# A change to a kernel

A Trainium2 kernel in raw Bass. Each change is traced through the code before it is run; then its result is given, and at the end why.

## The inputs

From the reference program:

~~~python
D_MODEL = 1024
BATCH = 1
SEQ = 256
DEPTH = 1
ROPE_THETA = 500000.0
EPS = 1e-6
Q_BLOCK = 128
A_HEADS = 8
A_KV_HEADS = 2
A_HEAD_DIM = 64
A_ROT_DIM = A_HEAD_DIM // 4
IDX_HEADS = 8
IDX_DIM = 64
IDX_ROT_DIM = IDX_DIM // 4
INDEX_TOPK_MAX = 256
B_HEADS = 8
B_Q_RANK = 256
B_KV_RANK = 128
B_NOPE_DIM = 64
B_ROPE_DIM = 32
B_V_DIM = 64
D_FF = 2816
CONV_WIDTH = 3
A_Q_W = A_HEADS * A_HEAD_DIM
A_KV_W = A_KV_HEADS * A_HEAD_DIM
IDX_Q_W = IDX_HEADS * IDX_DIM
B_OUT_W = B_HEADS * B_V_DIM
IN_SPLITS = [A_Q_W, A_KV_W, A_KV_W, IDX_Q_W, IDX_DIM, IDX_HEADS,
             B_Q_RANK, B_KV_RANK, B_ROPE_DIM, D_MODEL, D_MODEL]
IN_PROJ_W = int(sum(IN_SPLITS))
IN_OFFSETS = [int(o) for o in np.cumsum(IN_SPLITS)[:-1]]
DEPTH_2 = 2
N_MIXERS = 2
N_A_LAYERS = (DEPTH_2 + 1) // 2
N_B_LAYERS = DEPTH_2 // 2
HGRN_EXPAND = 128
HGRN_HEADS = D_MODEL // HGRN_EXPAND
HGRN_FDIM = HGRN_HEADS * HGRN_EXPAND
HGRN_IDIM = D_MODEL // HGRN_HEADS
HGRN_CHUNK = 64
ATTN_HEADS = 8
def setup_inputs(seed=0):
    out = dict(first_inputs(seed))
    for name, value in second_inputs(seed + 1).items():
        if name != "x":
            out[name + "_2"] = value
    return out
def setup_inputs(seed=0):
    import zlib
    import numpy as np
    out = dict(_drawn_inputs(seed))
    spreads = {}
    factors = {'idx_k_norm_g': 3.418,
     'q_a_norm_g': 8.0,
     'kv_a_norm_g': 8.0,
     'norm_ffn_g': 3.147,
     'conv_b': 5.811,
     'norm_mix_2': 3.91,
     'norm_ffn_2': 3.038,
     'hgrn_lb_logits_2': 6.549,
     'hgrn_out_norm_2': 4.887,
     'final_norm_2': 2.829}
    for name, (base, spread) in spreads.items():
        noise = np.random.default_rng([zlib.crc32(name.encode()), seed]).standard_normal(out[name].shape)
        drawn = base * np.exp(spread * noise) if base else spread * noise
        out[name] = __import__('jax').numpy.asarray(drawn.astype(out[name].dtype))
    for name, factor in factors.items():
        out[name] = (out[name] * factor).astype(out[name].dtype)
    return out
~~~

## The kernel

This version passes the check below. Parts that the changes do not touch are left out, as marked.

~~~python
import math
from contextlib import ExitStack
import concourse.bass as bass
import numpy as np
from concourse import mybir
F32 = mybir.dt.float32
F32R = mybir.dt.float32r
I32 = mybir.dt.int32
ALU = mybir.AluOpType
ACT = mybir.ActivationFunctionType
AX_X = mybir.AxisListType.X
P = 128
S = 256
TT = S // P
D = 1024
DC = D // P
NF = 2816
PAIRS = NF // 256
HEADS = 8
# ... lines 20 to 23 left out
MOBA_SCALE = 128 ** -0.5
EPS = 1e-6
# ... lines 26 to 42 left out
NEAR = 32
# ... lines 44 to 63 left out
def plan_granules():
    g, at = [], {}
    def mark(name):
        at[name] = len(g)
# ... lines 68 to 133 left out
    return g, at
def build(nc, a, out):
    granules, G = plan_granules()
# ... lines 137 to 142 stand in the diff
            return ctx.enter_context(nc.sbuf_tensor(name, shape, dt))
        raw = sb("raw", [P, RING, GW])
        w_hi = sb("w_hi", [P, RING, GW], F32R)
        w_lo = sb("w_lo", [P, RING, GW], F32R)
        x_both = sb("x_both", [P, DC, 2, S], F32R)
        x_hi, x_lo = x_both[:, :, 0, :], x_both[:, :, 1, :]
        hid_hi = sb("hid_hi", [P, 4, S], F32R)
        hid_lo = sb("hid_lo", [P, 4, S], F32R)
# ... lines 151 to 155 left out
        stat = sb("stat", [P, 196])
# ... lines 157 to 159 left out
        ps = ctx.enter_context(nc.psum_tensor("ps", [P, 8, 512], F32))
# ... lines 161 to 197 left out
        scaled = region(6144, TT, D)
        squared = region(8192, TT, D)
# ... lines 200 to 211 left out
        qm_T = region(0, HEADS, S)
        km_T = region(2048, HEADS, S)
# ... lines 214 to 217 left out
        ssq = stat[:, 0:18]
        var = stat[:, 18:36]
        rstd = stat[:, 36:54]
# ... lines 221 to 233 left out
        ssq_half, var_half = stat[:, 160:178], stat[:, 178:196]
# ... lines 235 to 238 left out
        names = """small_in mix_in first_in second_in first_hi first_lo gate_scale first_x taps_in pos_in posrow_in const_in shapes_in gain_in table_in masks_in final_in final2_in bias_out bias_in out_done
# ... lines 240 to 242 left out
            row_ready half_turned half_hi half_lo grow_in last_gate og_part og_scaled f_half f_sum q_half q_sum
            proj_copied gate_copied ssq6_ready var6_ready rstd6_ready c_scaled idx_ready qk_ready kr_ready
            group_done group_copied uq_part dots_done relu_done relu_used qb_copied qb_ready kv_copied v_copied
            scores_done neg_ready exp_done prob_ready probT_done probT_copied pv_done o_copied
            ohi_ready olo_ready
# ... lines 248 to 254 stand in the diff
        block = ctx.enter_context(nc.Block())
        def granule_views(n):
            name, layer, k0, kc, c0, cols = granules[n]
            dst = raw[:, n % RING, 0:kc * cols].rearrange("p (c n) -> p c n", c=kc)
            return dst, cols
        def turned(k, t, half):
            return (0 if k in (1, 4) else 4) + 2 * half + t
        EARLY_BANKS = (4, 6)
        early = ps[:, 4:8:2, :]
        def step(k, t, half):
            return 4 * (k - 1) + 2 * t + half + 1
# ... lines 266 to 272 left out
        def half_row(half):
            return slice(512 * half, 512 * half + 512)
        def f32(ap):
            return ap.bitcast(F32)
# ... lines 277 to 284 left out
        def _(sp):
            def load(n, i=None, step=None):
# ... lines 287 to 291 left out
                if i is None:
                    src = w[k0 * P:(k0 + kc) * P, c0:c0 + cols]
                elif step == "columns":
                    src = w[k0 * P:(k0 + kc) * P, bass.ds(sp.snap(i * 512 + c0), cols)]
                else:
                    src = w[bass.ds(sp.snap(i * 512 + k0 * P), kc * P), c0:c0 + cols]
# ... lines 298 to 341 left out
        def _(pool):
            then = Chain(pool, s["pool_step"])
            def power(src, dst, ready, n, signal):
                w = src.shape[1]
                pool.wait_ge(ready, n)
                pool.tensor_tensor(dst, src, minus_half[:, 0:w], ALU.pow).then_inc(signal, 1)
# ... lines 348 to 388 left out
            pool.wait_ge(s["pv_done"], 16)
            gain(2, a["norm_ffn_g"][0])
            inverse_rms(1)
# ... lines 392 to 406 stand in the diff
                pool.wait_ge(s["ssq_ready"], 6 + 2 * t)
                pool.tensor_tensor(h[:, t, :], scaled[:, t, :], rstd[:, 4 + t:5 + t].broadcast_to((P, D)), ALU.mult).then_inc(s["h_final"], 1)
            pool.memset(near.rearrange("p a b -> p (a b)"), 0.0)
            pool.memset(pairs.rearrange("p a b c -> p (a b c)"), 0.0).then_inc(s["pairs_zero"], 1)
            pool.wait_ge(s["row_ready"], step(3, 1, 1))
# ... lines 412 to 416 left out
            pool.wait_ge(s["row_ready"], step(5, 1, 1))
            gain(6, a["norm_mix_2"][1])
            pool.wait_ge(s["bias_out"], 16)
            for r in range(0, P, COPIES):
                pool.wait_ge(s["products_done"], G["ffn1"] + 3 + 3 * (r // COPIES))
# ... lines 422 to 424 left out
            pool.wait_ge(s["row_ready"], step(6, 1, 1))
# ... lines 426 to 429 left out
        def _(act):
            then = Chain(act, s["act_step"])
            def hi(n, i=None):
                more, turns = (0, 0) if i is None else (6 * i, 32 * i)
                _, _, _, kc, _, cols = granules[n]
                act.wait_ge(raw_in[n % RING], turns + 16 * (n // RING + 1))
                if n >= RING:
                    act.wait_ge(s["products_done"], more + (n - RING + 1))
                act.activation(w_hi[:, n % RING, 0:kc * cols], raw[:, n % RING, 0:kc * cols], ACT.Copy).then_inc(s["hi_ready"], 1)
# ... lines 439 to 441 left out
            def first_operand_hi(c0, c1):
                for c in range(c0, c1):
                    if c % 2 == 0:
                        act.wait_ge(s["xt_done"], c // 2 + 1)
                    act.activation(x_hi[:, c, :], ps[:, c // 2, 256 * (c % 2):256 * (c % 2) + 256], ACT.Copy,
                                   scale=vcol[:, 0, V_MIX1 + c:V_MIX1 + c + 1]).then_inc(s["xhi_ready"], 1)
# ... lines 448 to 451 left out
            def square(m, t, c):
                base, columns = ADDED[m]
                act.wait_ge(s["h_added"], base + ((2 if c == 0 else 3 + t) if columns else 2 * t + c + 1))
                col = 2 * m + t
                acc = (ssq if c else ssq_half)[:, col:col + 1]
                act.activation(xn[:, t, half_row(c)], h[:, t, half_row(c)], ACT.Square, accum_out=acc).then_inc(
                    s["ssq_ready" if c else "half_ready"], 1)
            def units(first, count, psum_scores, copy_o, extra):
                def exps(u):
                    act.wait_ge(s["neg_ready"], u + 1)
                    for j in range(2):
                        src, dst = psum_scores(u, j)
                        ins = act.activation(dst, src, ACT.Exp, scale=-1.0,
                                             bias=neg_max[:, 2 * (u % 2) + j:2 * (u % 2) + j + 1],
                                             accum_out=row_sum[:, 2 * (u % 2) + j:2 * (u % 2) + j + 1])
                    ins.then_inc(s["exp_done"], 1)
                def output(u):
                    act.wait_ge(s["pv_done"], u + 1)
                    copy_o(u)
                def turned_probs(u):
                    act.wait_ge(s["probT_done"], u + 1)
                    n, dst = prob_T_of(u)
                    act.activation(dst, ps[:, u % 2, 0:n], ACT.Copy).then_inc(s["probT_copied"], 1)
                if first == 0:
                    exps(0)
                    exps(1)
                    copy_gate(0, G["gate0"] + 1, 6)
                    for u in range(0, count, 2):
                        extra(u)
                        if u >= 2:
                            output(u - 2)
                        if u + 2 < count:
                            exps(u + 2)
                        if u >= 2:
                            output(u - 1)
                        turned_probs(u)
                        if u + 2 < count:
                            exps(u + 3)
                        turned_probs(u + 1)
                        extra(u + 1)
                    output(count - 2)
                    output(count - 1)
                    return
                for u in range(first, first + count):
                    if u + 1 < first + count:
                        exps(u + 1)
                    if u > first:
                        output(u - 1)
                    turned_probs(u)
                    extra(u)
                output(first + count - 1)
# ... lines 503 to 761 left out
                    post(10, n0 + 28, n0 + 31)
            def hi_next(n, i=None):
                if n < G["end"]:
# ... lines 765 to 786 stand in the diff
            act.dma_start(masks, a["pair_masks"]).then_inc(s["masks_in"], 16)
            for j in range(4):
                act.wait_ge(s["products_done"], nf + j + 1)
                act.activation(K[:, 2 * j:2 * j + 2, :], fq_sums(j)[:, :, S:2 * S], ACT.Copy).then_inc(s["f_half"], 1)
                hi(nf + 3 + j)
                act.wait_ge(s["f_sum"], j + 1)
                act.activation(K[:, 2 * j:2 * j + 2, :], K[:, 2 * j:2 * j + 2, :], ACT.Sigmoid).then_inc(s["f_sig"], 1)
            for j in range(4):
                act.wait_ge(s["products_done"], nf + 5 + j)
                act.activation(Q[:, 2 * j:2 * j + 2, :], fq_sums(4 + j)[:, :, S:2 * S], ACT.Copy).then_inc(s["q_half"], 1)
# ... lines 797 to 801 left out
            def copy_block(b):
                bank = 4 + 2 * (b % 2)
                act.wait_ge(s["products_done"], nf + 8 + 2 * b + 2)
                c = 512 * (b % 2)
                dst = (inp if b < 2 else ogate)[:, :, c:c + 512]
                act.activation(dst, ps[:, bank:bank + 2, :], ACT.Copy if b < 2 else ACT.Sigmoid).then_inc(
                    s["inp_copied"] if b < 2 else s["og_copied"], 1)
            def copy_gate_tile(t):
                act.wait_ge(s["og_part"] if t == 0 else s["products_done"], 1 if t == 0 else nf + 16)
                act.activation(ogate[:, t, 512:D], ps[:, 6 + t, :], ACT.Sigmoid).then_inc(s["og_copied"], 1)
# ... lines 812 to 818 left out
            def copy_corner(level, s0, n):
                act.wait_ge(s["pairs_done"], level + 1)
                src = ps[s0:s0 + n, 2:3, :] if n == NEAR else ps[s0:s0 + n, 0:2, :]
# ... lines 822 to 838 left out
            act.activation(pairs_x, ps[:, 4:6, :].rearrange("p a (b c) -> p (a b) c", c=P), ACT.Copy).then_inc(s["cross_copied"], 1)
            def square_out(t):
                act.wait_ge(s["o_done"], t + 1)
                for c in range(2):
                    acc = (ssq if c else ssq_half)[:, 8 + t:9 + t]
                    act.activation(xn[:, t, half_row(c)], ps[:, t + 2 * c, :], ACT.Square, accum_out=acc).then_inc(
# ... lines 845 to 851 left out
            hi(nh + 10)
            operand_hi(4, 1, 0)
            operand_hi(4, 1, 1)
            hi(nh + 11)
            border(5, 5, G["ffn1"])
# ... lines 857 to 867 stand in the diff
                    act.activation(v_m[:, :, 0:512], ps[:, 0:2, :], ACT.Copy).then_inc(s["mv_copied"], 1)
                    return
                for t in range(TT):
                    act.wait_ge(s["mv_part"] if t == 0 else s["products_done"], 1 if t == 0 else nm + 12)
                    act.activation(v_m[:, t, 512:D], ps[:, 6 + t, :], ACT.Copy).then_inc(s["mv_copied"], 1)
# ... lines 873 to 875 left out
            def first_exps(u):
                act.wait_ge(s["neg_ready"], u + 1)
                for j in range(2):
                    src, dst = scores2(u, j)
                    ins = act.activation(dst, src, ACT.Exp, scale=-1.0, bias=neg_max[:, j:j + 1], accum_out=row_sum[:, j:j + 1])
                ins.then_inc(s["exp_done"], 1)
            def copy_o2(u):
                t, j = (u - 16) % 2, (u - 16) // 2
                dst = (hid_hi if j < 2 else x_hi)[:, 2 * j:2 * j + 2, P * t:P * t + P]
                act.activation(dst,
                               ps[:, 4 + u % 2, 0:256].rearrange("p (a b) -> p a b", a=2), ACT.Copy).then_inc(s["mo_hi"], 1)
# ... lines 887 to 905 stand in the diff
            border(7, 7, G["ffn2"])
            ffn(G["ffn2"], 2)
            def scale_half(t):
                act.wait_ge(s["rstd_ready"], 17 + t)
                act.wait_ge(s["half_scaled"], t + 1)
                act.activation(h[:, t, 0:512], scaled[:, t, 0:512], ACT.Copy, scale=rstd[:, 16 + t:17 + t]).then_inc(s["out_a"], 1)
            for t in range(TT):
                act.wait_ge(s["last_added"], 2 * t + 2)
                act.activation(xn[:, t, 0:512], h[:, t, 0:512], ACT.Square, accum_out=ssq_half[:, t:t + 1]).then_inc(s["half_ready"], 1)
                act.wait_ge(s["last_added"], 2 * t + 3)
                if t == 1:
                    act.activation(xn[:, 1, 512:768], h[:, 1, 512:768], ACT.Square, accum_out=ssq_third).then_inc(s["half_ready"], 1)
                    act.wait_ge(s["last_added"], 6)
                    act.activation(xn[:, 1, 768:D], h[:, 1, 768:D], ACT.Square, accum_out=ssq[:, 17:18]).then_inc(s["ssq_ready"], 1)
                else:
                    act.activation(xn[:, 0, 512:D], h[:, 0, 512:D], ACT.Square, accum_out=ssq[:, 16:17]).then_inc(s["ssq_ready"], 1)
# ... lines 922 to 926 left out
        def _(dve):
            then = Chain(dve, s["dve_step"])
            def lo(n, i=None):
                _, _, _, kc, _, cols = granules[n]
                sl = slice(0, kc * cols)
                dve.wait_ge(s["hi_ready"], (n + 1) if i is None else 6 * i + (n + 1))
                dve.tensor_tensor(w_lo[:, n % RING, sl], raw[:, n % RING, sl], f32(w_hi[:, n % RING, sl]), ALU.subtract).then_inc(s["lo_ready"], 1)
            def lo_of(*ns):
                for n in ns:
                    lo(n)
# ... lines 937 to 945 left out
            def operand_lo(k, t, half, scale=1.0):
                dve.wait_ge(s["half_hi"], step(k, t, half))
                at = (slice(None), slice(4 * half, 4 * half + 4), slice(P * t, P * t + P))
                dve.scalar_tensor_tensor(x_lo[at], ps[:, turned(k, t, half), :].rearrange("p (a b) -> p a b", a=4), scale,
                                         f32(x_hi[at]), ALU.mult, ALU.subtract).then_inc(s["half_lo"], 1)
# ... lines 951 to 953 left out
                dve.tensor_scalar(var[:, c:c + 1], ssq[:, c:c + 1], 1.0 / D, EPS, ALU.mult, ALU.add).then_inc(s["var_ready"], 1)
# ... lines 955 to 969 left out
            def add(t, c, bank):
                hv = h[:, t, half_row(c)]
                return dve.tensor_tensor(hv, ps[:, bank, :], hv, ALU.add).then_inc(s["h_added"], 1)
            def add_columns(n0, bank):
                dve.wait_ge(s["products_done"], n0 + 2)
                dve.tensor_tensor(h[:, :, 0:512], ps[:, bank:bank + 2, :], h[:, :, 0:512], ALU.add).then_inc(s["h_added"], 2)
# ... lines 976 to 994 left out
            def down_ready(n_last, parts, t, c):
                if t == 0:
                    dve.wait_ge(s["part_done" if c else "column_done"], parts if c else 1 if parts == 4 else 2)
                elif c == 0:
                    dve.wait_ge(s["part_done"], parts + 1)
                else:
                    dve.wait_ge(s["products_done"], n_last + 1)
# ... lines 1002 to 1156 left out
            def units(first, count, hidden, after):
                def probs(u):
                    c = 2 * (u % 2)
                    dve.wait_ge(s["exp_done"], u + 1)
                    then(dve.reciprocal(row_inv[:, c:c + 2], row_sum[:, c:c + 2]))
                    for j in range(2):
                        if u < 16:
                            p = prob[:, u % 2, j, :]
                        else:
                            p = probm[:, u % 2, j, 0:(P if (u - 16) % 2 == 0 else S)]
                        ins = dve.tensor_scalar(p, p, row_inv[:, c + j:c + j + 1], None, ALU.mult)
                    ins.then_inc(s["prob_ready"], 1)
                if first == 0:
                    maxima(0)
                    maxima(1)
                    largest()
                    probs(0)
                    probs(1)
                    largest()
                    for u in range(0, count, 2):
                        if u + 2 < count:
                            maxima(u + 2)
                            maxima(u + 3)
                            probs(u + 2)
                        if u >= 2:
                            after(u - 2)
                        if u + 2 < count:
                            probs(u + 3)
                        if u >= 2:
                            after(u - 1)
                        hidden(u)
                    return
                for u in range(first, first + count):
                    probs(u)
                    after(u)
                    if u + 1 < first + count:
                        maxima(u + 1)
                    hidden(u)
# ... lines 1195 to 1287 left out
            def ffn(n0, f):
# ... lines 1289 to 1362 left out
                if f == 0:
                    hidden(9)
                    take(10, 0)
                    post_lo(9)
                    conv_taps(10, 0)
                    take(10, 1)
# ... lines 1369 to 1376 stand in the diff
                if n < G["end"]:
# ... lines 1378 to 1401 stand in the diff
                for half in range(2):
# ... lines 1403 to 1415 stand in the diff
                operand_lo(3, 1, half)
            dve.wait_ge(s["lo_ready"], nf + 1)
            lo_of(nf + 1, nf + 2)
            def sum_halves(dst, j, ready, signal):
                dve.wait_ge(s[ready], j + 1)
# ... lines 1421 to 1447 left out
            at = 0
# ... lines 1449 to 1498 left out
            dve.wait_ge(s["rstd_ready"], 9)
# ... lines 1500 to 1506 left out
            dve.wait_ge(s["rstd_ready"], 10)
# ... lines 1508 to 1514 left out
            operand_lo(4, 1, 1)
            lo(nh + 11)
            no = G["hout"]
            add_columns(no, 4)
            border(5, 5, G["ffn1"], out_adds(no, 6, 6))
# ... lines 1520 to 1526 stand in the diff
                dve.wait_ge(s["mo_hi"], u - 15)
                dst = slice(P * t, P * t + P)
                hi_part, lo_part = (hid_hi, hid_lo) if j < 2 else (x_hi, x_lo)
# ... lines 1530 to 1538 stand in the diff
            def mout_adds(t):
                for c in range(2):
                    dve.wait_ge(s["part_done"] if t == 0 else s["products_done"], 9 + c if t == 0 else no + 3 + c)
# ... lines 1542 to 1544 left out
            def add_last(t, c, part=None):
                if (t, c) == (1, 1) and part is None:
                    dve.wait_ge(s["products_done"], G["end"] - 1)
                elif part == 1:
                    dve.wait_ge(s["products_done"], G["end"])
# ... lines 1550 to 1555 left out
            def half_variances(t):
                dve.wait_ge(s["half_ready"], HALVES[8] + t + 1)
                then(dve.tensor_scalar(var_half[:, t:t + 1], ssq_half[:, t:t + 1], 1.0 / D, EPS, ALU.mult, ALU.add))
            def last_variance(t):
                dve.wait_ge(s["ssq_ready"], 17 + t)
                dve.scalar_tensor_tensor(var[:, 16 + t:17 + t], ssq[:, 16 + t:17 + t], 1.0 / D, var_half[:, t:t + 1],
                                         ALU.mult, ALU.add).then_inc(s["var_ready"], 1)
            def scale_by_gain(t):
                dve.wait_ge(s["last_added"], (2, 4)[t])
                dve.tensor_tensor(scaled[:, t, 0:512], h[:, t, 0:512], g_final[:, 0:512], ALU.mult).then_inc(s["half_scaled"], 1)
# ... lines 1566 to 1588 left out
        def _(pe):
            parts = ((x_hi, w_hi), (x_hi, w_lo), (x_lo, w_hi))
            hid_parts = ((hid_hi, w_hi), (hid_hi, w_lo), (hid_lo, w_hi))
            def split_ready(n, i=None):
                pe.wait_ge(s["lo_ready"], (n + 1) if i is None else 6 * i + (n + 1))
            def token_product(n, chunks, bank, first, last, ops=parts, i=None, ready=None, part=None, by_tile=False, closes=False):
# ... lines 1595 to 1614 left out
                if part != 0:
                    ins.then_inc(s["products_done"], 1)
            def token_tile(n, t, chunks, bank, first, last, ops=parts, ready=None, signals=(), between={}, by_column=False):
# ... lines 1618 to 1620 left out
                order = [(kk, c) for c in range(wide) for kk in range(kc)] if by_column else [(kk, c) for kk in range(kc) for c in range(wide)]
                for at, (kk, c) in enumerate(order):
                    for turn in between.get(at, ()):
                        turn_half(*turn)
                    if ready and c == 0:
# ... lines 1626 to 1631 stand in the diff
                        ins.then_inc(s["part_done"], 1)
# ... lines 1633 to 1648 stand in the diff
                    out = ps[:, bank + f, :].rearrange("p (a b) -> p a b", a=2)
                    for k in range(DC):
                        pe.matmul(out, w_hi[:, n % RING, 256 * k + P * f:256 * k + P * f + P], x_both[:, k, :, :],
                                  start=(k == 0), stop=False)
            def joined_low(n, bank, i=None):
                split_ready(n, i)
                for f in range(2):
                    for k in range(DC):
                        ins = pe.matmul(ps[:, bank + f, 0:S], w_lo[:, n % RING, 256 * k + P * f:256 * k + P * f + P], x_hi[:, k, :],
                                        start=False, stop=(k == DC - 1))
                ins.then_inc(s["products_done"], 1)
# ... lines 1660 to 1671 stand in the diff
                                  start=(k == 0 and t == 0), stop=False)
            def feature_low(n, banks):
                split_ready(n)
# ... lines 1675 to 1678 left out
                ins.then_inc(s["products_done"], 1)
            def stage_by_feature(n, k_turn, free=None, turns_after=2):
                ready = operand_ready(k_turn)
                banks = ((0, 1), (2, 3), EARLY_BANKS)
                for g in range(3):
                    if g == turns_after:
                        for half in range(2):
# ... lines 1686 to 1695 stand in the diff
            def keep_busy(bank, count, operand):
                for _ in range(count):
                    pe.matmul(ps[:, bank, 0:P], operand, operand, start=True, stop=True)
# ... lines 1699 to 1709 left out
            def turn_half(k, t, half):
                pe.wait_ge(s["row_ready"], step(k, t, half))
                for c in range(4):
                    ins = pe.transpose(ps[:, turned(k, t, half), P * c:P * c + P], xn[:, t, 512 * half + P * c:512 * half + P * c + P], ident)
                ins.then_inc(s["half_turned"], 1)
            def operand_ready(k):
                def ready(t, c):
                    if c % 4 == 0:
                        pe.wait_ge(s["half_lo"], step(k, t, c // 4))
# ... lines 1719 to 1938 left out
            for t in range(TT):
                for c in range(2):
                    token_tile(ba + c, t, 0, 2 * c, True, True, signals=(3,) if t == 0 else (),
                               between={2: [(1, 0, c)]} if t == 1 else {},
                               ready=out_ready if c == 0 else None)
            def out_product(n0, bank0, bank1, k, early, late):
                ready = operand_ready(k)
# ... lines 1946 to 1957 left out
            def ffn(n0, f, k_turn):
                def up(p, n, i=None):
                    twice = 0 if i is None else 4 * i
                    for half in range(2):
# ... lines 1962 to 1969 stand in the diff
                    token_product(n, 2 * (p % 2), 4, p == 0, last, hid_parts, i=i, by_tile=last, closes=closes)
                def first_down_high_first(n):
                    for x, w in ((hid_hi, w_hi), (hid_hi, w_lo), (hid_lo, w_hi)):
                        if w is w_lo:
                            split_ready(n)
                        elif x is hid_hi:
                            pe.wait_ge(s["hhi_ready"], 4)
                            pe.wait_ge(s["hi_ready"], n + 1)
                        else:
                            pe.wait_ge(s["hlo_ready"], 4)
                        for kk in range(2):
                            for t in range(TT):
                                for c in range(2):
                                    w0 = D * kk + 512 * c
                                    ins = pe.matmul(ps[:, 4 + 2 * c + t, :], x[:, kk, P * t:P * t + P], w[:, n % RING, w0:w0 + 512],
                                                    start=(x is hid_hi and w is w_hi and kk == 0), stop=False)
                    ins.then_inc(s["products_done"], 1)
                def last_down_high_first(p, n):
# ... lines 1988 to 1994 stand in the diff
                            split_ready(n)
                        for c in range(2):
# ... lines 1997 to 2004 stand in the diff
                    token_tile(n, t, 2 * (p % 2), 4, False, p == PAIRS - 1, hid_parts, signals=signals, between=between, by_column=True)
                stage_by_feature(n0, k_turn, free=20 if f == 2 else None)
                pe.wait_ge(s["up_taken"], 2 * PAIRS * f + 2)
# ... lines 2008 to 2024 left out
                    down(10, n0 + 32, last=True)
                    return
                down_tile(9, n0 + 31, 0)
# ... lines 2028 to 2034 stand in the diff
            ffn(G["ffn0"], 0, 2)
            nf = G["hf"]
            stage_by_feature(nf, 3, turns_after=3)
# ... lines 2038 to 2040 left out
            def products(level):
                if level >= 1:
                    pe.wait_ge(s["x_ready"], level)
                if level < 6:
                    n, first, apart, bank = NEAR, range(0, P, NEAR), 0, level % 2
                    if level >= 2:
                        pe.wait_ge(s["pairs_used"], level - 1)
                elif level == 6:
                    n, first, apart, bank = NEAR, (0, 64), NEAR, 2
                else:
                    n, first, apart, bank = 64, (0,), 64, 0
                    pe.wait_ge(s["pairs_used"], 6)
                q = Q if level == 0 else QA
                for t in range(TT):
                    for head in range(HEADS):
                        at = n * (HEADS * t + head)
# ... lines 2057 to 2062 left out
            for n in range(8):
                if n in (0, 2):
                    pe.wait_ge(s["q_sum"], 2 if n == 0 else 3)
                block_n, bank = n // 2, 4 + 2 * (n // 2 % 2)
# ... lines 2067 to 2086 left out
            def values(t):
                for head in range(HEADS):
                    dst = ps[:, t + 2 * (head // 4), P * (head % 4):P * (head % 4) + P]
# ... lines 2090 to 2096 left out
            values(1)
            token_tile(nh + 7, 1, 4, 6, False, True, between={1: [(4, 0, 0)], 2: [(4, 0, 1)]})
            out_product(G["hout"], 4, 6, 4, [(4, 1, 0), (4, 1, 1)], {1: [(5, 0, 0)], 2: [(5, 0, 1)]})
# ... lines 2100 to 2108 stand in the diff
                    for x, ready in ((x_hi, "half_hi"), (x_lo, "half_lo")):
                        pe.wait_ge(s[ready], step(6, t, g))
                        for k in range(4):
                            pe.matmul(ps[:, t, :], x[:, 4 * g + k, P * t:P * t + P], w_hi[:, (nm + g) % RING, 512 * k:512 * k + 512],
                                      start=(g == 0 and k == 0 and x is x_hi), stop=False)
            def values_low(t, g):
# ... lines 2115 to 2118 left out
                if t == 1:
                    ins.then_inc(s["products_done"], 1)
# ... lines 2121 to 2128 left out
            qk_product(0)
            qk_product(1)
            qk_product(2)
# ... lines 2132 to 2138 stand in the diff
                    ins = pe.matmul(dst, qm_T[:, head, P * t:P * t + P], km_T[:, head, 0:n], start=True, stop=True)
                return ins
            def values2(u):
# ... lines 2142 to 2147 stand in the diff
                    for k in range(kt):
                        at = P * (kt * hh + k)
                        ins = pe.matmul(ps[:, 4 + u % 2, P * hh:P * hh + P], v_m[:, k, P * head:P * head + P],
                                        flat[:, at:at + P], start=(k == 0), stop=(k == kt - 1))
                return ins
            def filler2(u):
                if u < 20:
# ... lines 2155 to 2161 stand in the diff
                            ins.then_inc(s["mv_part"], 1)
                if u == 21:
                    pe.wait_ge(s["mo_lo"], 4)
                    for t in range(TT):
                        pe.wait_ge(s["mv_copied"], 2 + t)
# ... lines 2167 to 2172 left out
            pe.wait_ge(s["mv_copied"], 1)
            units(16, 8, scores2, values2, lambda u: (probm, 1 + (u - 16) % 2), filler2)
            for t in range(TT):
                pe.wait_ge(s["mo_lo"], 7 + t)
                for c in range(2):
                    token_tile(G["mout"] + 2 + c, t, 4, (6, 2)[c], False, True, signals=(3,) if t == 0 else (),
                               between={1: [(7, 0, 0)], 2: [(7, 0, 1)]} if (t, c) == (1, 1) else {})
# ... lines 2180 to 2200 left out
~~~

## The check

Each version is built for the chip and then run in the instruction-level simulator with its race detector on. The run must end, and the outputs must be finite and agree with the reference within bounds. A version can fail by a data race, a semaphore race, a deadlock, NaN or inf, wrong values, a read of memory that it has not written, or a refusal by the build. The simulator fills memory that was never written with NaN and refuses most reads of bytes that still belong to an earlier tile.

## Change 1, to the kernel above

~~~diff
--- before.py
+++ after.py
@@ -137,6 +137,7 @@
     RING = 3
     GW = 2048
     QK = (2, 3, 4, 5, 6, 7, 8, 9)
+    QK_BANKS = (6, 2, 4, 6, 6, 6, 6, 6)
     ahead2 = {16: (8,), 17: (9,), 18: (10,), 19: (11,), 20: (12,), 21: (13, 14), 22: (15,)}
     with ExitStack() as ctx:
         def sb(name, shape, dt=F32):
@@ -248,7 +249,7 @@
             up_half up_taken conv_first conv_step conv_done mo_lo ob_lo part_done column_done b_gated a_gated masks_ready gated hid_ready hhi_ready hlo_ready
             f_sig f_ready q_ready x_ready pairs_zero pairs_done pairs_used pairs_copied
             cross_done cross_copied inp_copied og_copied o_done lb_ready
-            mqk_copied mv_copied mv_part mo_hi dve_step act_step pool_step""".split()
+            mqk_part mqk_half low_half hi_half mqk_copied mv_copied mv_part mo_hi dve_step act_step pool_step""".split()
         s = {n: ctx.enter_context(nc.semaphore(n)) for n in names}
         raw_in = [ctx.enter_context(nc.semaphore(f"raw_in{i}")) for i in range(RING)]
         x_in = [ctx.enter_context(nc.semaphore(f"x_in{i}")) for i in range(TT)]
@@ -392,15 +393,18 @@
             pool.wait_ge(s["row_ready"], step(2, 1, 1))
             gain(3, a["norm_mix_2"][0])
             for t in range(TT):
-                power(var[:, 6 + t:7 + t], rstd[:, 6 + t:7 + t], s["var_ready"], 6 + 2 * t, s["rstd_ready"])
+                power(var[:, 6 + t:7 + t], rstd[:, 6 + t:7 + t], s["var_ready"], 5 + 2 * t, s["rstd_ready"])
                 if t == 0:
                     n = G["hf"]
                     pool.wait_ge(s["row_ready"], step(3, 0, 1))
                     pool.wait_ge(s["hi_ready"], n + 1)
                     pool.wait_ge(s["lo_ready"], n)
-                    pool.tensor_tensor(w_lo[:, n % RING, :], raw[:, n % RING, :], f32(w_hi[:, n % RING, :]), ALU.subtract).then_inc(s["lo_ready"], 1)
+                    pool.wait_ge(s["low_half"], 1)
+                    sl = slice(0, GW // 2)
+                    pool.tensor_tensor(w_lo[:, n % RING, sl], raw[:, n % RING, sl], f32(w_hi[:, n % RING, sl]), ALU.subtract).then_inc(s["lo_ready"], 1)
             for t in range(TT):
                 power(var[:, 4 + t:5 + t], rstd[:, 4 + t:5 + t], s["var_ready"], 8, s["rstd_ready"])
+            pool.wait_ge(s["half_lo"], step(3, 1, 1))
             for t in range(TT):
                 pool.wait_ge(s["rstd_ready"], 7 + t)
                 pool.wait_ge(s["scaled_done"], 2 * t + 2)
@@ -765,22 +769,30 @@
                     hi(n, i)
             ffn(f0, 0)
             nf = G["hf"]
-            def square_both(t):
-                for c in range(2):
-                    square(2, t, c)
-                for c in range(2):
-                    n = 2 * t + c
-                    act.wait_ge(s["scaled_done"], n + 1)
-                    acc = (ssq if c else ssq_half)[:, 6 + t:7 + t]
-                    act.activation(squared[:, t, half_row(c)], scaled[:, t, half_row(c)], ACT.Square, accum_out=acc).then_inc(
-                        s["ssq_ready" if c else "half_ready"], 1)
+            def square_scaled(t, c):
+                act.wait_ge(s["scaled_done"], 2 * t + c + 1)
+                acc = (ssq if c else ssq_half)[:, 6 + t:7 + t]
+                act.activation(squared[:, t, half_row(c)], scaled[:, t, half_row(c)], ACT.Square, accum_out=acc).then_inc(
+                    s["ssq_ready" if c else "half_ready"], 1)
+            def hi_by_feature(n, f):
+                act.wait_ge(raw_in[n % RING], 16 * (n // RING + 1))
+                act.wait_ge(s["products_done"], n - RING + 1)
+                src = raw[:, n % RING, :].rearrange("p (k n) -> p k n", k=DC)[:, :, P * f:P * f + P]
+                dst = w_hi[:, n % RING, :].rearrange("p (k n) -> p k n", k=DC)[:, :, P * f:P * f + P]
+                act.activation(dst, src, ACT.Copy).then_inc(s["hi_ready" if f else "hi_half"], 1)
             hi(nf)
-            square_both(0)
+            for c in range(2):
+                square(2, 0, c)
+            for c in range(2):
+                square_scaled(0, c)
             hi(nf + 1)
             for half in range(2):
                 operand_hi(3, 0, half)
-            hi(nf + 2)
-            square_both(1)
+            square(2, 1, 0)
+            hi_by_feature(nf + 2, 0)
+            square(2, 1, 1)
+            square_scaled(1, 0)
+            hi_by_feature(nf + 2, 1)
             for half in range(2):
                 operand_hi(3, 1, half)
             act.dma_start(g_final[:, :], a["final_norm_2"].partition_broadcast(P)).then_inc(s["final2_in"], 16)
@@ -857,11 +869,16 @@
             ffn(G["ffn1"], 1)
             border(6, 6, G["mq"])
             nm = G["mq"]
-            def copy_qk(i):
-                n = nm + QK[i]
-                act.wait_ge(s["products_done"], n + 1)
-                dst = (km_T if i % 2 else qm_T)[:, 2 * (i // 2):2 * (i // 2) + 2, :].rearrange("p a b -> p (a b)")
-                act.activation(dst, ps[:, 6 + i % 2, :], ACT.Copy, scale=1.0 if i % 2 else MOBA_SCALE).then_inc(s["mqk_copied"], 1)
+            def copy_qk(i, half):
+                if half == 0:
+                    act.wait_ge(s["mqk_part"], i + 1)
+                else:
+                    act.wait_ge(s["products_done"], nm + QK[i] + 1)
+                dst = (km_T if i % 2 else qm_T)[:, 2 * (i // 2) + half, :]
+                act.activation(dst, ps[:, QK_BANKS[i] + half, S:2 * S], ACT.Copy, scale=1.0 if i % 2 else MOBA_SCALE).then_inc(s["mqk_half"], 1)
+            def copy_qk_both(i):
+                for half in range(2):
+                    copy_qk(i, half)
             def copy_v(b):
                 if b == 0:
                     act.wait_ge(s["products_done"], nm + 2)
@@ -887,19 +904,22 @@
             hi(nm + 3)
             copy_v(0)
             hi(nm + 4)
-            copy_qk(0)
+            copy_qk_both(0)
             hi(nm + 5)
-            copy_qk(1)
+            copy_qk_both(1)
             hi(nm + 6)
-            copy_qk(2)
+            copy_qk_both(2)
             first_exps(16)
+            copy_qk(3, 0)
             hi(nm + 7)
-            copy_qk(3)
+            copy_qk(3, 1)
             def fill_work2(u):
+                if u < 20:
+                    copy_qk(u - 12, 0)
                 for n in ahead2.get(u, ()):
                     hi(nm + n)
                 if u < 20:
-                    copy_qk(u - 12)
+                    copy_qk(u - 12, 1)
                 if u == 20:
                     copy_v(1)
             units(16, 8, scores2, copy_o2, fill_work2)
@@ -1369,8 +1389,8 @@
                     lo(n0 + 31)
                     conv_taps(10, 1)
                     hidden(10)
+                    lo(n0 + 32)
                     post_lo(10)
-                    lo(n0 + 32)
                 else:
                     post(10, n0 + 31)
             def lo_next(n, i=None):
@@ -1378,24 +1398,25 @@
                     lo(n, i)
             ffn(f0, 0)
             nf = G["hf"]
-            def add_scaled(t):
-                for c in range(2):
-                    down_ready(nf - 1, 4, t, c)
-                    add(t, c, 4 + 2 * c + t)
+            def add_row(t, c):
+                down_ready(nf - 1, 4, t, c)
+                add(t, c, 4 + 2 * c + t)
+            def by_final_gain(t):
                 for c in range(2):
                     dve.wait_ge(s["h_added"], 5 + 2 * t + c)
                     dve.tensor_tensor(scaled[:, t, half_row(c)], h[:, t, half_row(c)], g_final[:, half_row(c)], ALU.mult).then_inc(s["scaled_done"], 1)
             def both_variances(t):
                 v, q = slice(4 + t, 5 + t), slice(6 + t, 7 + t)
                 dve.wait_ge(s["half_ready"], 3 + 2 * t)
-                then(dve.tensor_scalar(var_half[:, v], ssq_half[:, v], 1.0 / D, EPS, ALU.mult, ALU.add))
+                dve.tensor_scalar(var_half[:, v], ssq_half[:, v], 1.0 / D, EPS, ALU.mult, ALU.add)
+                then(dve.tensor_scalar(var_half[:, q], ssq_half[:, v], EPS / D, EPS * EPS, ALU.mult, ALU.add))
                 dve.wait_ge(s["ssq_ready"], 5 + 2 * t)
-                then(dve.scalar_tensor_tensor(var[:, v], ssq[:, v], 1.0 / D, var_half[:, v], ALU.mult, ALU.add))
-                then(dve.tensor_scalar(var_half[:, q], var[:, v], EPS, None, ALU.mult))
+                then(dve.scalar_tensor_tensor(var_half[:, q], ssq[:, v], EPS / D, var_half[:, q], ALU.mult, ALU.add))
                 dve.wait_ge(s["half_ready"], 4 + 2 * t)
                 then(dve.scalar_tensor_tensor(var_half[:, q], ssq_half[:, q], 1.0 / D, var_half[:, q], ALU.mult, ALU.add))
                 dve.wait_ge(s["ssq_ready"], 6 + 2 * t)
-                dve.scalar_tensor_tensor(var[:, q], ssq[:, q], 1.0 / D, var_half[:, q], ALU.mult, ALU.add).then_inc(s["var_ready"], 2)
+                dve.scalar_tensor_tensor(var[:, q], ssq[:, q], 1.0 / D, var_half[:, q], ALU.mult, ALU.add).then_inc(s["var_ready"], 1)
+                dve.scalar_tensor_tensor(var[:, v], ssq[:, v], 1.0 / D, var_half[:, v], ALU.mult, ALU.add).then_inc(s["var_ready"], 1)
             def scale_both(t):
                 dve.wait_ge(s["rstd_ready"], 5 + t)
                 dve.wait_ge(s["grow_in"], 32)
@@ -1403,13 +1424,24 @@
                     sl = half_row(half)
                     dve.scalar_tensor_tensor(xn[:, t, sl], scaled[:, t, sl], rstd[:, 6 + t:7 + t], g_row[:, sl],
                                              ALU.mult, ALU.mult).then_inc(s["row_ready"], 1)
+            dve.wait_ge(s["hi_ready"], nf + 1)
+            dve.tensor_tensor(w_lo[:, nf % RING, GW // 2:GW], raw[:, nf % RING, GW // 2:GW], f32(w_hi[:, nf % RING, GW // 2:GW]),
+                              ALU.subtract).then_inc(s["low_half"], 1)
             dve.wait_ge(s["final_in"], 16)
-            add_scaled(0)
+            add_row(0, 0)
+            add_row(0, 1)
+            by_final_gain(0)
             both_variances(0)
             scale_both(0)
-            for half in range(2):
-                operand_lo(3, 0, half)
-            add_scaled(1)
+            add_row(1, 0)
+            operand_lo(3, 0, 0)
+            operand_lo(3, 0, 1)
+            add_row(1, 1)
+            by_final_gain(1)
+            dve.wait_ge(s["scaled_done"], 4)
+            dve.wait_ge(s["ssq_ready"], 7)
+            dve.tensor_tensor_reduce(squared[:, 1, 512:D], scaled[:, 1, 512:D], scaled[:, 1, 512:D], 1.0, 0.0, ALU.mult, ALU.add,
+                                     accum_out=ssq[:, 7:8]).then_inc(s["ssq_ready"], 1)
             both_variances(1)
             scale_both(1)
             for half in range(2):
@@ -1520,7 +1552,18 @@
             ffn(G["ffn1"], 1)
             border(6, 6, G["mq"], down_adds(G["mq"] - 1, 7))
             nm = G["mq"]
-            lo_of(nm + 3, nm + 4, nm + 5, nm + 6)
+            def sum_qk(i, half):
+                dve.wait_ge(s["mqk_half"], 2 * i + half + 1)
+                dst = (km_T if i % 2 else qm_T)[:, 2 * (i // 2) + half, :]
+                dve.scalar_tensor_tensor(dst, ps[:, QK_BANKS[i] + half, 0:S], 1.0 if i % 2 else MOBA_SCALE, dst,
+                                         ALU.mult, ALU.add).then_inc(s["mqk_copied"], 1)
+            lo_of(nm + 3, nm + 4)
+            for i in range(2):
+                sum_qk(i, 0)
+                sum_qk(i, 1)
+                lo(nm + 5 + i)
+            sum_qk(2, 0)
+            sum_qk(2, 1)
             maxima(16)
             def output_lo(u):
                 t, j = (u - 16) % 2, (u - 16) // 2
@@ -1530,9 +1573,17 @@
                 dve.tensor_tensor(lo_part[:, 2 * j:2 * j + 2, dst], ps[:, 4 + u % 2, 0:256].rearrange("p (a b) -> p a b", a=2),
                                   f32(hi_part[:, 2 * j:2 * j + 2, dst]), ALU.subtract).then_inc(s["mo_lo"], 1)
             def hidden2(u):
+                lo(nm + u - 9)
                 if u > 16:
                     output_lo(u - 1)
-            units(16, 8, hidden2, lambda u: lo(nm + u - 9))
+                if u < 20:
+                    sum_qk(u - 12, 0)
+            def after2(u):
+                if u == 16:
+                    sum_qk(3, 0)
+                if u <= 20:
+                    sum_qk(u - 13, 1)
+            units(16, 8, hidden2, after2)
             lo(nm + 15)
             output_lo(23)
             no = G["mout"]
@@ -1626,6 +1677,8 @@
                         ready(t, chunks + kk)
                     w0 = kk * cols + 512 * c
                     for q, (x, w) in enumerate(ops):
+                        for turn in between.get((at, q), ()):
+                            turn_half(*turn)
                         ins = pe.matmul(ps[:, bank + 2 * c + t, :], x[:, chunks + kk, P * t:P * t + P], w[:, n % RING, w0:w0 + 512],
                                         start=(first and kk == 0 and q == 0), stop=(last and kk == kc - 1 and q == 2))
                     if at in signals:
@@ -1633,16 +1686,6 @@
                 if t == 1:
                     ins.then_inc(s["products_done"], 1)
                 return ins
-            def feature_product(n, bank, i=None, ready=None):
-                split_ready(n, i)
-                for f in range(2):
-                    for k in range(DC):
-                        if ready and f == 0:
-                            ready(k)
-                        for q, (x, w) in enumerate(parts):
-                            ins = pe.matmul(ps[:, bank, S * f:S * f + S], w[:, n % RING, 256 * k + P * f:256 * k + P * f + P],
-                                            x[:, k, :], start=(k == 0 and q == 0), stop=(k == DC - 1 and q == 2))
-                ins.then_inc(s["products_done"], 1)
             def joined_high(n, bank, i=None):
                 pe.wait_ge(s["hi_ready"], (n + 1) if i is None else 6 * i + (n + 1))
                 for f in range(2):
@@ -1660,12 +1703,19 @@
             def feature_both(n, bank, i=None):
                 joined_high(n, bank, i)
                 joined_low(n, bank, i)
-            def feature_high(n, banks, t, ready=None, f_turns={}):
-                pe.wait_ge(s["hi_ready"], n + 1)
+            def feature_high(n, banks, t, ready=None, turns={}, halves=False):
+                if halves:
+                    pe.wait_ge(s["hi_half"], 1)
+                else:
+                    pe.wait_ge(s["hi_ready"], n + 1)
                 at_t = slice(P * t, P * t + P)
                 for f in range(2):
                     out = ps[:, banks[f], :].rearrange("p (a b) -> p a b", a=2)
+                    if halves and f == 1:
+                        pe.wait_ge(s["hi_ready"], n + 1)
                     for k in range(DC):
+                        for turn in turns.get((f, k), ()):
+                            turn_half(*turn)
                         if ready and f == 0:
                             ready(t, k)
                         pe.matmul(out[:, :, at_t], w_hi[:, n % RING, 256 * k + P * f:256 * k + P * f + P], x_both[:, k, :, at_t],
@@ -1686,10 +1736,9 @@
                             turn_half(k_turn, 1, half)
                     if g == 1 and free:
                         pe.wait_ge(s["h_added"], free)
-                    feature_high(n + g, banks[g], 0, ready if g == 0 else None)
-                if turns_after == 3:
-                    for half in range(2):
-                        turn_half(k_turn, 1, half)
+                    late = g == 2 and turns_after == 3
+                    feature_high(n + g, banks[g], 0, ready if g == 0 else None, halves=late,
+                                 turns={(0, 7): [(k_turn, 1, 0)], (1, 4): [(k_turn, 1, 1)]} if late else {})
                 for g in range(3):
                     feature_high(n + g, banks[g], 1, ready if g == 0 else None)
                     feature_low(n + g, banks[g])
@@ -1962,8 +2011,11 @@
                         if p >= 1:
                             pe.wait_ge(s["up_taken"], twice + 2 * (PAIRS * f + p - 1) + half + 1)
                         joined_high(n + half, 2 * half, i)
-                    for half in range(2):
-                        joined_low(n + half, 2 * half, i)
+                        if f == 0:
+                            joined_low(n + half, 2 * half, i)
+                    if f != 0:
+                        for half in range(2):
+                            joined_low(n + half, 2 * half, i)
                 def down(p, n, i=None, last=False, closes=False):
                     first = 3 + PAIRS * f + p + 1
                     pe.wait_ge(s["hlo_ready"], first if i is None else 2 * i + first)
@@ -1988,7 +2040,7 @@
                     at = 3 + PAIRS * f + p + 1
                     pe.wait_ge(s["hhi_ready"], at)
                     pe.wait_ge(s["hi_ready"], n + 1)
-                    for x, w in ((hid_hi, w_hi), (hid_lo, w_hi), (hid_hi, w_lo)):
+                    for x, w in ((hid_hi, w_hi), (hid_hi, w_lo), (hid_lo, w_hi)):
                         if x is hid_lo:
                             pe.wait_ge(s["hlo_ready"], at)
                         if w is w_lo:
@@ -1997,8 +2049,8 @@
                             for kk in range(2):
                                 w0 = D * kk + 512 * c
                                 ins = pe.matmul(ps[:, 4 + 2 * c, :], x[:, 2 * (p % 2) + kk, 0:P], w[:, n % RING, w0:w0 + 512],
-                                                start=False, stop=(w is w_lo and kk == 1))
-                            if w is w_lo:
+                                                start=False, stop=(x is hid_lo and kk == 1))
+                            if x is hid_lo:
                                 ins.then_inc(s["part_done" if c else "column_done"], 1)
                 def down_tile(p, n, t, signals=(), between={}):
                     pe.wait_ge(s["hlo_ready"], 3 + PAIRS * f + p + 1)
@@ -2028,7 +2080,7 @@
                 last_down_high_first(10, n0 + 32)
                 down_tile(9, n0 + 31, 1)
                 if f == 0:
-                    down_tile(10, n0 + 32, 1, signals=(1,), between={3: [(k_turn + 1, 0, 0)]})
+                    down_tile(10, n0 + 32, 1, signals=(1,), between={(3, 1): [(k_turn + 1, 0, 0)]})
                     turn_half(k_turn + 1, 0, 1)
                 else:
                     down_tile(10, n0 + 32, 1, signals=(1,), between={1: [(k_turn + 1, 0, 0)], 2: [(k_turn + 1, 0, 1)]})
@@ -2100,9 +2152,20 @@
             ffn(G["ffn1"], 1, 5)
             nm = G["mq"]
             def qk_product(i):
-                if i >= 2:
-                    pe.wait_ge(s["mqk_copied"], i - 1)
-                feature_product(nm + QK[i], 6 + i % 2)
+                n = nm + QK[i]
+                pe.wait_ge(s["hi_ready"], n + 1)
+                for f in range(2):
+                    if i >= 3:
+                        pe.wait_ge(s["mqk_copied"], (2 * (i - 1) if i > 3 else 0) + f + 1)
+                    bank = QK_BANKS[i] + f
+                    out = ps[:, bank, :].rearrange("p (a b) -> p a b", a=2)
+                    for k in range(DC):
+                        pe.matmul(out, w_hi[:, n % RING, 256 * k + P * f:256 * k + P * f + P], x_both[:, k, :, :], start=(k == 0), stop=False)
+                    split_ready(n)
+                    for k in range(DC):
+                        ins = pe.matmul(ps[:, bank, 0:S], w_lo[:, n % RING, 256 * k + P * f:256 * k + P * f + P], x_hi[:, k, :],
+                                        start=False, stop=(k == DC - 1))
+                    ins.then_inc(s["products_done"] if f else s["mqk_part"], 1)
             def values_high(t):
                 for g in range(2):
                     pe.wait_ge(s["hi_ready"], nm + g + 1)
@@ -2132,7 +2195,7 @@
             def scores2(u):
                 t, j = (u - 16) % 2, (u - 16) // 2
                 n = P if t == 0 else S
-                pe.wait_ge(s["mqk_copied"], 2 * j + 2)
+                pe.wait_ge(s["mqk_copied"], 4 * j + 4)
                 for hh in range(2):
                     head = 2 * j + hh
                     dst = ps[:, 2 + u % 2, n * hh:n * hh + n]
@@ -2142,6 +2205,8 @@
                 t, j = (u - 16) % 2, (u - 16) // 2
                 kt = 1 + t
                 pe.wait_ge(s["mv_copied"], 1 if j < 2 else 2 + t)
+                if j == 0:
+                    pe.wait_ge(s["mqk_copied"], 5 + t)
                 flat = probm_T[:, u % 2].rearrange("p a b c -> p (a b c)")
                 for hh in range(2):
                     head = 2 * j + hh
@@ -2155,7 +2220,7 @@
                     qk_product(u - 12)
                 if u == 20:
                     for t in range(TT):
-                        pe.wait_ge(s["mqk_copied"], 7 + t)
+                        pe.wait_ge(s["mqk_copied"], 15 + t)
                         token_tile(nm + 10, t, 0, 6, True, False)
                         ins = token_tile(nm + 11, t, 4, 6, False, True)
                         if t == 0:
~~~

### Trace

1. Hunks in order.
 - `QK_BANKS` added; semaphores `mqk_part mqk_half low_half hi_half` added.
 - Pool: `power` for column 6+t waits 5+2t; half of granule nf's `w_lo` stays on Pool behind `low_half`; a `half_lo` wait precedes the writes of `h`.
 - ACT at border 3: split squares, and `hi_by_feature` for nf+2.
 - ACT `copy_qk(i, half)` reads columns S:2S; its calls and `fill_work2` change.
 - DVE: `lo(n0 + 32)` goes ahead of `post_lo(10)`. The border has `add_row`, new variance algebra, half of `w_lo`, and a `tensor_tensor_reduce`.
 - DVE: `sum_qk`, and new `hidden2`/`after2`.
 - PE: `between` with (at, q) keys, `feature_product` removed, `feature_high` with turns and halves, reordered `up` and `last_down_high_first`, new `qk_product`, new waits in `scores2`, `values2` and `filler2`.

2. `var_ready`. The earlier wait of 6 for t=0 with increments of 2 puts the count at 4 before the border. Now var[6] gives 5, var[4] gives 6, var[7] gives 7, var[5] gives 8. Pool waits 5 and 7 for columns 6 and 7, then 8 for columns 4 and 5. Each wait covers the write of its column. `rstd_ready` still goes 5, 6, 7, 8, which fits `scale_both` and the later 7+t.

3. Variance arithmetic. The old value was EPS·(ssq/D + EPS) plus the scaled term. The new one is ssq_half·EPS/D + EPS², plus ssq·EPS/D, plus the two scaled halves: the same sum. Is var_half[v] read stale, since its writer lacks `then`? The Trainium skill warns that DVE does not make a same-engine read safe without a semaphore. Three chained instructions follow the writer before the read. The skill states that the Vector queue is strict FIFO, and `then` waits for the increment of each of these three, which are issued after the writer, so this closes.

4. Squares at t=1. ACT gives `half_ready` 5 by `square(2,1,0)`, `ssq_ready` 7 by `square(2,1,1)` and `half_ready` 6 by `square_scaled(1,0)`. DVE does `dve.wait_ge(s["ssq_ready"], 7)` before its own increment to 8. Could two engines' increments swap? No: DVE's comes after ACT's seventh, and the next ACT one (`square_out`) sits behind `o_done`, far downstream of Pool's wait of 8. The reduce reads scaled[1, 512:D] behind `scaled_done` 4, writes squared[1, 512:D], which ACT no longer writes, and puts its sum of squares in ssq[7]. That column is read behind `ssq_ready` 8. Operands are fp32 SBUF in the same partitions. Its builder signature is not printed.

5. Split `w_lo` for nf. DVE waits `hi_ready` nf+1, and ACT's `hi(nf)` waits `products_done` nf-2, so the slot's old user is finished. DVE writes columns 1024:2048. Pool waits `low_half` 1, writes 0:1024 and raises `lo_ready` to nf+1. PE therefore sees both halves. Can DVE stall for ever on `hi_ready`? That needs granule nf-3, which precedes the final down tiles and needs none of the border's adds.

6. Border cycle. PE's down tile for t=1 signals `part_done` at index 1, then at (3,1) turns (3,0,0), which needs `row_ready` 9 from `scale_both(0)`: DVE does that before any t=1 add. The transpose lands in bank 4, already read by `add(0,0)`, while the open group is in bank 7. DVE adds (1,0), then `operand_lo(3,0,*)` needs ACT's `operand_hi(3,0,*)`, which comes before `square(2,1,0)`. `hi_by_feature(nf+2, 0)` waits `products_done` nf, met when the tile ends. PE in `feature_high` g=2 waits `hi_half`, writes bank 4, and at k=7 waits `row_ready` 11. That needs `rstd_ready` 6, hence ssq 8 and half 6, all produced before ACT's operand_hi(3,1). No cycle.

7. Banks there: turns (3,1,0) and (3,1,1) go to 5 and 7, emptied by the t=1 adds. Feature writes use 4 and 6, whose transposes were read before `half_lo` 10, which g=0 awaited. f=1 waits `hi_ready` nf+3, and its weights are columns 128..255 of each k, exactly what `hi_by_feature(…,1)` writes. Pool's new `half_lo` 12 wait needs DVE's operand_lo(3,1,1), which needs nothing from Pool but what Pool has already issued.

8. FFN reorders. `last_down_high_first` now does hi·hi, hi·lo, lo·hi; the stop and both signals moved to `x is hid_lo`, the final round, with its `hlo_ready` wait. In `up` for f=0, low products of half 0 run before the wait on half 1's bank; banks 0,1 against 2,3 are distinct. `lo` on DVE depends on `hi_ready`, not on that later product. DVE's `lo(n0+32)` before `post_lo(10)` needs ACT's `hi(n0+32)`; its exact place in ACT's `ffn` is left out, but hi needs only its own granule's load and granule n0+29's product.

9. QK product values. Columns 0:S take w_hi·x_hi plus w_lo·x_hi; S:2S take w_hi·x_lo. ACT copies S:2S scaled, DVE adds scaled 0:S in place behind `mqk_half` 2i+half+1. One PSUM and one SBUF input: legal. The start matmul covers the full bank, so accumulation bits are right.

10. QK banks. i=0: 6,7; i=1: 2,3; i=2: 4,5; i≥3: 6,7. i=3 waits `mqk_copied` 1 and 2 (i=0's halves); i=4 waits 7 and 8 (i=3's); i=7 waits 13 and 14 (i=6's). Filler 20 waits 15 and 16 for banks 6 and 7. `scores2(16)` uses bank 2 behind 4, so i=1 is read out. `values2(16)` and (17) use banks 4 and 5 behind 5 and 6, which are i=2's halves. ACT's read precedes DVE's through `mqk_half`. ACT copies half 0 behind `mqk_part` while PE writes the next bank: no collision.

11. Cycle in the units. DVE at u=16: probs(16), sums (3,0),(3,1), maxima(17), lo(nm+7), sum (4,0). The last needs ACT's extra(16), after exps(17), satisfied by maxima(17), and PE's qk4, whose granule nm+6 was split earlier. u=17: sum (4,1), maxima(18) with scores2(18) needing 8: reached at u=16. Then lo(nm+8), output_lo(16), sum (5,0); qk5 uses nm+7, split. u=19: scores2(20) needs 12, reached by (5,1) at u=18; sum (7,0) uses nm+9, split at u=18. u=20: (7,1) gives 16, needed by scores2(22). ACT's hi(nm+8) between the copies needs granule nm+5, qk3, done. The PE call of `qk_product(3)` and the PE unit body are left out; the printed waits all find an earlier producer.

12. Other callers of the removed `feature_product` could sit in left-out lines; none is printed.

13. Forecast: no fault follows from the printed lines. The riskiest new access is PE writing banks 4 and 5 in `values2` after i=2's sums, closed by `pe.wait_ge(s["mqk_copied"], 5 + t)`. Residual doubt lies in the reduce's builder form and the unseen PE unit order. A pass is expected.

Verdict before the run: it passes the check (chance of passing: 84 in 100).

### Result

The version passed the check.

## Why change 1 passed

A near version failed with a data race:

~~~text
RaceCondition: Single-core race (core 0)
READ(stat) without proper synchronization with prior op WRITE(stat) which is Activation instruction #317, but this READ is only synchronized with Activation instructions through #315.
Prior Instruction I-1285 : ACT Activation wait:S[h_added]>=8 out=[dt.float32@xn_set+1536:[[2048, 128], [1, 512]], dt.float32@stat_set+5:[[196, 128], [1, 1]]] in=[dt.float32@h_set+1536:[[2048, 128], [1, 512]], 0, 1, 0] func=ActivationFunctionType.Square  update:S[ssq_ready]++1
[cut]
~~~

From that version to this one:

~~~diff
--- before.py
+++ after.py
@@ -1440,4 +1440,5 @@
             by_final_gain(1)
             dve.wait_ge(s["scaled_done"], 4)
+            dve.wait_ge(s["ssq_ready"], 7)
             dve.tensor_tensor_reduce(squared[:, 1, 512:D], scaled[:, 1, 512:D], scaled[:, 1, 512:D], 1.0, 0.0, ALU.mult, ALU.add,
                                      accum_out=ssq[:, 7:8]).then_inc(s["ssq_ready"], 1)
~~~

The most fragile place is `ssq_ready`, which ACT and DVE now both increment for the second row tile. ACT's `square(2, 1, 1)` writes `ssq[:, 5:6]` and makes the count 7. DVE's `tensor_tensor_reduce` writes `ssq[:, 7:8]` and makes it 8. `both_variances(1)` waits for 7 before reading column 5, then for 8 before reading column 7.

`dve.wait_ge(s["ssq_ready"], 7)` ahead of the reduce fixes that order: DVE cannot increment until ACT's write is complete.

The near version lacks only that line. Its reduce waits for `scaled_done` 4, which DVE itself produces, so its increment can be the seventh. The wait for 7 then passes while ACT's Square may be running. The message names that writer: waiting on `h_added` >= 8, output `stat_set+5`, update `ssq_ready`. It says the read of `stat` is synchronized only through Activation instruction #315, not #317. The reader is cut off; it is likely the `scalar_tensor_tensor` reading `ssq[:, v]` with v = 5.

The deciding rule comes from the code and the message: where two engines' increments are unordered, a count that one engine's increment can meet without the other's does not show whose write finished. The near version's harm on a chip is not run.

The trace in hindsight. Step 4 decided it: it asked whether the two engines' increments could swap, and closed that with `ssq_ready` 7, ACT's increment before DVE's 8. The near version confirms that risk. Step 13 ranked the reuse of banks 4 and 5 as riskiest instead, though step 4's access is the one shown to break. Steps 8, 11 and 12 rested partly on left-out lines: ACT's place for `hi(n0 + 32)`, the PE unit body and the call for product 3, and possible callers of `feature_product`. The pass settles those for the check, together with the builder form of the reduce left open in steps 4 and 13.

To carry over. When part of a reduction moves to a second engine that increments the same semaphore, check for each threshold that the increments come in a forced order, so that the wait for the first engine's write cannot be met by the second engine's increment.
